# A change to a kernel

A Trainium2 kernel in raw Bass. Each change is traced through the code before it is run; then its result is given, and at the end why.

## The inputs

From the reference program:

~~~python
D_MODEL = 1024
BATCH = 1
SEQ = 512
DEPTH = 1
HEAD_DIM = 64
PLE_DIM = 256
RMS_EPS = 1e-6
DIL_HEADS = 8
DIL_PATTERNS = ((128, 1), (512, 4), (2048, 16))
DIL_BLOCK = 128
NSA_HEADS = 8
NSA_KV_HEADS = 2
CMP_BLOCK = 32
CMP_STRIDE = 16
CMP_HIDDEN = 256
SLC_BLOCK = 64
SLC_TOP_N = 16
SLC_FORCE = 1e9
WIN_SIZE = 512
WIN_BLOCK = 128
NSA_Q_CHUNK = 64
N_EXPERTS = 64
TOP_K = 8
N_GROUPS = 8
TOP_GROUPS = 4
EXPERT_HIDDEN = 256
SHARED_HIDDEN = 256
ROUTED_SCALE = 2.5
MOE_BLOCK = 256
A_WIDTH = DIL_HEADS * HEAD_DIM
B_WIDTH = NSA_HEADS * HEAD_DIM
KV_WIDTH = NSA_KV_HEADS * HEAD_DIM
IN_SIZES = (A_WIDTH, A_WIDTH, A_WIDTH, B_WIDTH, KV_WIDTH, KV_WIDTH, KV_WIDTH, KV_WIDTH, KV_WIDTH, KV_WIDTH, 3 * NSA_HEADS, D_MODEL, D_MODEL)
IN_COLS = sum(IN_SIZES)
kernel_name = "hybrid_dilated_nsa_moe_block"
~~~

The reference program's inputs, by name, type and shape:

~~~text
x: float32 [1, 512, 1024]
p: float32 [1, 1, 512, 256]
g_mix: float32 [1, 1024]
w_in: float32 [1, 1024, 4888]
cmp_pos_k: float32 [1, 32, 64]
cmp_w1_k: float32 [1, 2048, 256]
cmp_b1_k: float32 [1, 256]
cmp_w2_k: float32 [1, 256, 64]
cmp_pos_v: float32 [1, 32, 64]
cmp_w1_v: float32 [1, 2048, 256]
cmp_b1_v: float32 [1, 256]
cmp_w2_v: float32 [1, 256, 64]
w_branch_a: float32 [1, 512, 1024]
w_branch_b: float32 [1, 512, 1024]
w_out: float32 [1, 1024, 1024]
g_ffn: float32 [1, 1024]
w_router: float32 [1, 1024, 64]
router_bias: float32 [1, 64]
w_gate: float32 [1, 64, 1024, 256]
w_up: float32 [1, 64, 1024, 256]
w_down: float32 [1, 64, 256, 1024]
ws_gate: float32 [1, 1024, 256]
ws_up: float32 [1, 1024, 256]
ws_down: float32 [1, 256, 1024]
g_ple: float32 [1, 1024]
w_ple_gate: float32 [1, 1024, 1024]
w_ple: float32 [1, 256, 1024]
g_final: float32 [1024]
~~~

## The kernel

This version passes the check below. Parts that the changes do not touch are left out, as marked.

~~~python
from contextlib import ExitStack
import numpy as np
import concourse.bass as bass
from concourse import mybir
F32 = mybir.dt.float32
F32R = mybir.dt.float32r
I32 = mybir.dt.int32
BF16 = mybir.dt.bfloat16
ALU = mybir.AluOpType
ACT = mybir.ActivationFunctionType
AX_X = mybir.AxisListType.X
P = 128
S = 512
D = 1024
NT = S // P
KD = D // P
# ... lines 17 to 28 left out
NC = S // CMP_STRIDE - 1
NE = 64
NG = 8
EH = 256
CAP = 128
# ... lines 34 to 41 left out
WORK = 6600
# ... lines 43 to 67 left out
    for c, _ in WO:
# ... lines 69 to 120 left out
    return np.ascontiguousarray(np.concatenate([a for _, a in parts], axis=1).astype(np.float32)), place
def build(nc, a, dbg=None):
# ... lines 123 to 128 left out
    with ctx:
# ... lines 130 to 147 left out
        C = {k: cst[:, o:o + n] for k, (o, n) in place.items()}
# ... lines 149 to 160 left out
        bank = [ps(f"bank{i}", [P, 512]) for i in range(8)]
        def psv(i, *shape):
            n = int(np.prod(shape))
            v = bank[i][:, 0:n]
            if len(shape) == 2:
                return v.rearrange("p (a b) -> p a b", a=shape[0])
            return v
# ... lines 168 to 186 left out
        for n, (name, _) in enumerate(pieces):
# ... lines 188 to 196 left out
        for n, (name, _) in enumerate(pieces):
# ... lines 198 to 208 left out
        def rest_of_piece(buf, slot):
            nc.gpsimd.tensor_tensor(w6_hl[:, slot, 1], raw_at[buf], w6_hl[:, slot, 0].bitcast(F32), ALU.subtract).then_inc(s_split, 1)
# ... lines 211 to 343 left out
        def front_gpsimd(pool):
# ... lines 345 to 347 left out
            for n in range(2, N_ACT_HI):
                pool.wait_ge(s_w_hi, n + 1)
                rest_of_piece(buf_of[n], slot_at[n])
                if n == 2:
                    for t in range(NT):
                        pool.wait_ge(s_ms, t + 1)
                        nc.gpsimd.tensor_tensor(rr[:, t:t + 1], ms[:, t:t + 1], C["nhalf"][:, 0:1], ALU.pow).then_inc(s_rr, 1)
# ... lines 355 to 367 left out
        def front_tensor(pe):
            def part(f, j):
                v = products[f]
                out = bank_of(f)
                if j == 0 and f >= 4:
                    pe.wait_ge(F["evicted"], bank_before.get(f, f - 2) + 1)
# ... lines 374 to 400 left out
            def scores(i):
# ... lines 402 to 407 left out
                for t in range(NT) if u["br"] == 0 else (u["qt"],):
                    for hh in range(2):
                        rows = slice(64 * hh, 64 * hh + 64)
# ... lines 411 to 490 left out
        def front_vector(dve):
            def rest_first(n):
                dve.wait_ge(s_w_hi, n + 1)
                nc.vector.tensor_tensor(w6_hl[:, slot_at[n], 1], raw_at[buf_of[n]], w6_hl[:, slot_at[n], 0].bitcast(F32), ALU.subtract).then_inc(s_split, 1)
            rest_first(0)
            dve.wait_ge(s_g, 16)
            for k in range(KD):
# ... lines 498 to 501 left out
                nc.vector.scalar_tensor_tensor(out=x_hl[:, 1, k, :], in0=x_T[:, k, :], scalar=g_col[:, k:k + 1], in1=x_hl[:, 0, k, :].bitcast(F32),
                                               op0=ALU.mult, op1=ALU.subtract).then_inc(s_lo, 1)
# ... lines 504 to 561 left out
            def add_bias(i):
# ... lines 563 to 566 left out
                if u["br"] == 0:
# ... lines 568 to 576 left out
                    nc.vector.tensor_tensor(s4, s4, c_max.unsqueeze(3).to_broadcast([P, 2, NT, NC]), ALU.subtract).then_inc(s_c, 1)
# ... lines 578 to 612 left out
            for f in range(N_FIRST):
                if f == 4:
                    dve.wait_ge(s_hg, 1)
                    nc.vector.tensor_tensor(gn_hl[:, 1], gn_w, gn_hl[:, 0].bitcast(F32), ALU.subtract).then_inc(s_hg, 1)
# ... lines 617 to 642 left out
            for k in range(KD):
                dve.wait_ge(s_yhi, k + 1)
                nc.vector.tensor_tensor(x_hl[:, 1, k, :], yT[:, k, :], x_hl[:, 0, k, :].bitcast(F32), ALU.subtract).then_inc(s_ylo, 1)
        def front_scalar(act):
# ... lines 647 to 671 left out
            nc.scalar.activation(gates, psv(BT[0], NT, 24), ACT.Sigmoid).then_inc(s_hg, 1)
# ... lines 673 to 689 left out
            def copies(i):
# ... lines 691 to 693 left out
                for hh in range(2):
                    act.wait_ge(F["transposed"], 2 * i + hh + 1)
                    rows, n = (slice(0, NC), S) if u["br"] == 0 else (slice(0, P), n_of(u))
                    nc.scalar.copy(pT[rows, i % 2, hh, 0:n], bank[BT[hh]][rows, 0:n]).then_inc(F["copied"], 1)
# ... lines 698 to 724 left out
        def wk(n, *dims):
            v = work[:, at[0]:at[0] + n]
            at[0] += n
            if len(dims) == 2:
                return v.rearrange("p (a b) -> p a b", a=dims[0])
            if len(dims) == 3:
                return v.rearrange("p (a b c) -> p a b c", a=dims[0], b=dims[1])
            return v
# ... lines 733 to 750 left out
        NS = len(steps)
        LEAD = 8
        GROUPS = [list(range(g, min(g + 4, NS))) for g in range(0, NS, 4)]
        first_step, last_step = {}, {}
        for s, u in enumerate(steps):
            for r, _, _, _ in u:
                first_step.setdefault(r, s)
                last_step[r] = s
# ... lines 759 to 777 stand in the diff
        etab = wk(NOV).bitcast(I32)
        ntot = wk(1).bitcast(I32)
        q128 = wk(NOV)
        order = wk(NE).bitcast(I32)
        onehot = wk(NT * CAP // 2).bitcast(BF16).rearrange("p (a b) -> p a b", a=NT)
        listed, place4 = wk(4 * LIST, 4, LIST), wk(4)
        sg, hid = wk(EH), wk(EH)
        hT = wk(2 * CAP, 2, CAP)
# ... lines 786 to 788 left out
        sco, sel, selm, rep, wn, pos1 = (wk(NT * NE, NT, NE) for _ in range(6))
        wk16 = lambda n: wk(n // 2).bitcast(BF16)
        mask, smask = (wk16(NT * NE).rearrange("p (a b) -> p a b", a=NT) for _ in range(2))
        ones16, tri16, ident16 = (wk16(P) for _ in range(3))
        above, perm16, e_col16 = wk16(NE), wk16(NE), wk16(2)
        g8 = wk(NT * NG * 8, NT * NG, 8)
        gs, gm, gneg, rank = (wk(NT * NG, NT, NG) for _ in range(4))
        m8 = wk(NT * 8, NT, 8)
        wsum = wk(NT)
        cnt_sb = wk(P)
        keys, perm = (wk(NE) for _ in range(2))
        own_key, my_rank = wk(1), wk(1)
        wnT = wk(NT * P, NT, P)
        maskT = wk16(NT * P).rearrange("p (a b) -> p a b", a=NT)
        assert at[0] <= WORK, at[0]
        tile = C["slot"][:, 0:NOV]
# ... lines 805 to 807 left out
        shid = sb("shared_hidden", G0 + 6144, [P, NT, EH])
        shT = [sb(f"shared_hT{t}", o, [P, 2, P]) for t, o in enumerate((G0 + 7168, place["mfull"][0], place["mfull"][0] + 256, N0))]
        wsd = [sb("w_shared_down0", K0 + (at_moe + 7) // 8 * 8, [P, D]), sb("w_shared_down1", place["dist"][0], [P, D])]
# ... lines 811 to 817 stand in the diff
        gu_at = [X0, X0 + 6144, X0 + 12288, R0, G0, Y0]
        down_at = [X0 + 4096, X0 + 10240, X0 + 16384, R0 + 4096, G0 + 4096, K0 + WORK - 3072]
        raw = [sb(f"gate_up{b}", o, [P, 2, 2048])[:, :, :] for b, o in enumerate(gu_at)]
        Wd = [sb(f"down{b}", o, [P, 2, D])[:, :, :] for b, o in enumerate(down_at)]
        osb_t = sb("rows_out", G0 + 6144, [P, 2, D])
        osb = [osb_t[:, b, :] for b in range(2)]
        xgT = sb("xgT", K0 + WORK - 1024, [P, KD, CAP])[:, :, :]
        xg_t = sb("xg", X0 + 18432, [P, 2, D])
        xg = [xg_t[:, b, :] for b in range(2)]
        cn = ("gu_half sig merged_pe merged mt_hi mt_lo wo_done h_done ms rr xn stored xt_done xt_dve xt_act r_done listing_pe listing_act listing_dve listing_pool "
              "gu_done silu hid hT_pe hT dn_done dn_out tables").split()
        M = {n: sem("m_" + n) for n in cn}
        LISTING = {}
        for engine, done in (("pe", "counts maskT_pe wnT_pe sorted sorted_too pos_pe before_pe offs_pe"), ("act", "sco maskT wnT part0 part1 part2"),
                             ("pool", "rest0 rest1"), ("dve", "mask wn cnt_sb perm perm32 smask order over_pe over")):
# ... lines 833 to 839 left out
        dn = "oh list idx xt_pe x_in gu silu hid hT_pe hT dn o_dve o_act".split()
        E = {n: sem("e_" + n) for n in dn}
        s_xz = sem("s_xz")
        BL, BX, BH, BT2, BO = 0, (1, 2), 3, 4, (5, 6)
# ... lines 844 to 855 stand in the diff
                dve.wait_ge(E["list"], s if s > 4 else s - 1)
            pieces = []
# ... lines 858 to 862 left out
            for r, row, n, at_ in pieces:
                last = nc.vector.tensor_tensor(hot_of(s)[:, :, row:row + n], C["slot"][:, at_:at_ + n].unsqueeze(1).to_broadcast([P, NT, n]),
                                               posm[:, r, :].unsqueeze(2).to_broadcast([P, NT, n]), ALU.is_equal)
            last.then_inc(E["oh"], 1)
        def take_lists(dve, g, src):
            n, to = len(GROUPS[g]), slice(GROUPS[g][0], GROUPS[g][-1] + 1)
            dve.wait_ge(E["list"], to.stop)
            nc.vector.tensor_copy(listed[:, 0:n, :], src[:, 0:LIST * n].rearrange("p (s c) -> p s c", s=n))
            dve.drain()
            nc.vector.scalar_tensor_tensor(out=place4[:, 0:n], in0=listed[:, 0:n, 0], scalar=float(S), in1=listed[:, 0:n, 1], op0=ALU.add, op1=ALU.add)
            nc.vector.tensor_tensor(listed[:, 0:n, 3], listed[:, 0:n, 3], listed[:, 0:n, 4], ALU.add)
            dve.drain()
            nc.vector.tensor_copy(idx[:, to], place4[:, 0:n])
            nc.vector.scalar_tensor_tensor(out=dst[:, to], in0=place4[:, 0:n], scalar=8.0, in1=listed[:, 0:n, 2], op0=ALU.mult, op1=ALU.add)
            nc.vector.tensor_tensor(wts[:, to], listed[:, 0:n, 3], listed[:, 0:n, 5], ALU.add).then_inc(E["idx"], 1)
        def gather(pool, s):
# ... lines 879 to 881 left out
            nc.gpsimd.indirect_dma_start(out=xg[s % 2], out_offset=None, in_=xn2_d,
                                         in_offset=bass.IndirectOffsetOnAxis(ap=idx[:, s:s + 1], axis=0),
                                         bounds_check=S - 1, oob_is_err=False).then_inc(xg_f[s % 2], 16)
        def load_gate_up(sp, e, r):
            sp.dma_start(raw[slot_of[r]].rearrange("p i n -> p (i n)"), a["w_gate_up"][e]).then_inc(s_raw[slot_of[r]], 16)
        def load_down(sp, e, r):
            sp.dma_start(Wd[slot_of[r]], a["w_down"][0].rearrange("e (p c) n -> e p c n", c=2)[e]).then_inc(s_wd[slot_of[r]], 16)
        def middle_sync(sp):
# ... lines 890 to 898 left out
            sp.dma_start(wsd[1][:, :], a["ws_down"][0, P:2 * P, :]).then_inc(s_wsd, 16)
            sp.wait_ge(s_split, WO_PIECE + KD)
# ... lines 901 to 910 stand in the diff
        def middle_gpsimd(pool):
            for n in range(WM_PIECE + 5, WO_PIECE + KD):
                pool.wait_ge(s_w_hi, N_ACT_HI + n - WM_PIECE - 4)
                rest_of_piece(buf_of[n], SLOT_OF[n - WM_PIECE])
            for t in range(NT):
                pool.wait_ge(M["ms"], t + 1)
                nc.gpsimd.tensor_tensor(xpart[:, 4 + t:5 + t], xpart[:, t:t + 1], C["nhalf"][:, 0:1], ALU.pow).then_inc(M["rr"], 1)
            pool.wait_ge(M["wo_done"], 4 * NT)
            for b in range(2):
                nc.gpsimd.memset(xg[b], 0.0).then_inc(s_xz, 1)
            for c in range(2):
                pool.wait_ge(*LISTING["part%d" % c])
                nc.gpsimd.tensor_tensor(wn, wn, weight_part(c), ALU.subtract).then_inc(M["listing_pool"], 1)
# ... lines 924 to 927 left out
        def shared_transposes(pe, t):
            pe.wait_ge(M["hid"], t + 1)
            for c in range(2):
                last = nc.tensor.transpose(bank[7 * (t // 2)][:, (t % 2) * 256 + c * P:(t % 2) * 256 + (c + 1) * P], shid[:, t, c * P:(c + 1) * P], ident)
            last.then_inc(M["hT_pe"], 1)
        def shared_turned(act, t):
            act.wait_ge(M["hT_pe"], 2 * (t // 2) + 2)
            nc.scalar.copy(shT[t][:, :, :], bank[7 * (t // 2)][:, (t % 2) * 256:(t % 2) * 256 + 256].rearrange("p (c n) -> p c n", c=2)).then_inc(M["hT"], 1)
# ... lines 936 to 952 left out
        def middle_tensor(pe):
# ... lines 954 to 965 left out
            def out_proj(t, q, chunks_=range(KD)):
# ... lines 967 to 972 left out
                if k == KD - 1:
                    last.then_inc(M["wo_done"], 1)
# ... lines 975 to 990 left out
            def shared_up(t, ks=range(KD)):
                for k in ks:
                    last = nc.tensor.matmul(bank[t][:, :], xn2T[:, k, t * P:(t + 1) * P], wsg[:, k, :, :],
                                            start=k == 0, stop=k == KD - 1)
                if k == KD - 1:
                    last.then_inc(M["gu_done"], 1)
                elif (t, k) == (3, 3):
                    last.then_inc(M["gu_half"], 1)
# ... lines 999 to 1021 left out
            shared_up(0, range(1))
# ... lines 1023 to 1031 stand in the diff
            for t in range(NT):
                last = nc.tensor.matmul(bank[7][:, 128:128 + NE], ones16, mask[:, t, :], start=t == 0, stop=t == NT - 1)
            last.then_inc(M["listing_pe"], 1)
# ... lines 1035 to 1044 stand in the diff
                nc.tensor.matmul(bank[7][:, 192 + t * NE:192 + (t + 1) * NE], maskT[0:NE, t, :], perm16[0:NE, :], start=True, stop=True)
            nc.tensor.matmul(bank[7][0:1, 448:512], e_col16[0:NE, 0:1], perm16[0:NE, :], start=True, stop=True).then_inc(M["listing_pe"], 1)
# ... lines 1047 to 1057 left out
            last.then_inc(M["listing_pe"], 1)
            pe.wait_ge(*LISTING["order"])
# ... lines 1060 to 1077 stand in the diff
            nc.tensor.matmul(bank[4][:, 384:448], novT[0:NE, :], C["tri64"][0:NE, :], start=True, stop=True)
            nc.tensor.matmul(bank[4][:, 448:512], novT[0:NE, :], ident[0:NE, 0:NE], start=True, stop=True).then_inc(M["listing_pe"], 1)
        def middle_scalar(act):
# ... lines 1081 to 1097 left out
            act.wait_ge(M["wo_done"], NT)
# ... lines 1099 to 1122 left out
            nc.scalar.copy(weight_part(0), psv(5, NT, NE)).then_inc(M["listing_act"], 1)
# ... lines 1124 to 1126 left out
            for t in range(NT):
                act.wait_ge(M["gu_done"], t + 1)
                nc.scalar.activation(shid[:, t, :], bank[t][:, 0:EH], ACT.Silu, scale=xpart[:, 4 + t:5 + t]).then_inc(M["silu"], 1)
            for t in range(2):
                shared_turned(act, t)
        def middle_vector(dve):
            def rest_of_m(k):
                dve.wait_ge(M["mt_hi"], k + 1)
                nc.vector.tensor_tensor(m_lo[:, k, :].rearrange("p (t n) -> p t n", t=NT), mT[:, k, :].rearrange("p (t n) -> p t n", t=NT),
                                        m_hi[:, :, k, :].bitcast(F32), ALU.subtract).then_inc(M["mt_lo"], 1)
# ... lines 1137 to 1145 left out
            rest_of_m(KD - 1)
            dve.wait_ge(s_xagain, 16)
# ... lines 1148 to 1155 stand in the diff
            def turned_rows(t):
                dve.wait_ge(M["xt_done"], t + 1)
                nc.vector.tensor_tensor(xn2T[:, 0:4, t * P:(t + 1) * P], psv(4, 4, P), g2_col[:, 0:4].unsqueeze(2).to_broadcast([P, 4, P]),
                                        ALU.mult).then_inc(M["xt_dve"], 1)
            for t in range(NT):
                if t:
                    turned_rows(t - 1)
                dve.wait_ge(M["wo_done"], 2 * NT + 2 * t + 2)
# ... lines 1164 to 1183 left out
            before = C["before8"].rearrange("p (a b) -> p a b", a=NG).unsqueeze(1).to_broadcast([P, NT, NG, NG])
# ... lines 1185 to 1218 left out
            nc.vector.tensor_tensor(wn, wn, wsum.unsqueeze(2).to_broadcast([P, NT, NE]), ALU.mult).then_inc(M["listing_dve"], 1)
# ... lines 1220 to 1226 left out
            nc.vector.scalar_tensor_tensor(out=above[0:NE], in0=keys[0:NE], scalar=own_key[0:NE], in1=C["ones"][0:NE, 0:NE],
                                           op0=ALU.is_gt, op1=ALU.mult)
            dve.drain()
            nc.vector.tensor_reduce(my_rank[0:NE], above[0:NE], axis=AX_X, op=ALU.add)
            dve.drain()
            nc.vector.tensor_scalar(perm16[0:NE], C["slot"][0:NE, 0:NE], my_rank[0:NE], None, ALU.is_equal).then_inc(M["listing_dve"], 1)
            nc.vector.tensor_scalar(perm[0:NE], C["slot"][0:NE, 0:NE], my_rank[0:NE], None, ALU.is_equal)
            nc.vector.tensor_scalar(above[0:NE], C["slot"][0:NE, 0:NE], my_rank[0:NE], None, ALU.is_ge).then_inc(M["listing_dve"], 1)
# ... lines 1235 to 1238 left out
            nc.vector.tensor_scalar(pos1, psv(6, NT, NE), 1.0, None, ALU.add)
            dve.drain()
            nc.vector.tensor_tensor(rep, pos1, smask, ALU.mult)
# ... lines 1242 to 1248 stand in the diff
                if s == 1:
                    dve.wait_ge(*LISTING["part0"])
                    nc.vector.tensor_scalar(beyond[0:NE, 0:P], bank[5][0:NE, 256:256 + P], C["cap_col"][0:NE], None, ALU.subtract).then_inc(M["listing_dve"], 1)
            take_lists(dve, 0, bank[4][:, 256:256 + 4 * LIST])
            def shared_rows(t):
                dve.wait_ge(M["silu"], t + 1)
                nc.vector.scalar_tensor_tensor(out=shid[:, t, :], in0=bank[t][:, EH:2 * EH], scalar=xpart[:, 4 + t:5 + t], in1=shid[:, t, :],
                                               op0=ALU.mult, op1=ALU.mult).then_inc(M["hid"], 1)
# ... lines 1257 to 1301 left out
        last6 = [slot_of[r] for r in load_order[-6:]]
# ... lines 1303 to 1321 left out
        assert x_last == last_step[load_order[NE - 4]] == NS - 3 and last_step[load_order[NE - 3]] == NS - 2
# ... lines 1323 to 1328 left out
        part = small[:, 96:112]
        half_sums = small[:, 112:128]
        WG_ORDER = (6, 7, 0, 1, 2, 3, 4, 5)
        def rest_of_gate(n):
            k = WG_ORDER[n]
            nc.vector.wait_ge(T["w_hi"], n + 1)
            nc.vector.scalar_tensor_tensor(out=wg_lo[k], in0=wg_raw[k], scalar=gpk[:, k:k + 1], in1=wg_hi[k].bitcast(F32),
                                           op0=ALU.mult, op1=ALU.subtract).then_inc(T["w_lo"], 1)
        def gathered_transposes(half, src, s):
            rows = src.rearrange("q (p k) -> q k p", k=KD)
# ... lines 1339 to 1350 stand in the diff
            for c in range(2):
                last = nc.tensor.transpose(bank[BT2][:, c * P:(c + 1) * P], rows[:, c, :], ident)
            last.then_inc(s["hT_pe"], 1)
        def down_products(wd, s):
# ... lines 1355 to 1358 left out
            last.then_inc(s["dn"], 1)
        def step_down_products(s):
            for i in range(2):
                for c in range(2):
                    for r, row, n, _ in steps[s]:
                        rows = slice(row, row + n)
                        last = nc.tensor.matmul(bank[BO[i]][rows, :], hT[:, c, rows], Wd[slot_of[r]][:, c, i * 512:(i + 1) * 512],
                                                start=c == 0, stop=c == 1)
            last.then_inc(E["dn"], 1)
        def experts_sync(sp):
            expert = {}
            def number(x):
                r = load_order[x]
                expert[x] = sp.value_load(order[0:1, r:r + 1], min_val=0, max_val=NE - 1)
            def half_of_gate_up(x, i):
                slot = slot_of[load_order[x]]
                sp.dma_start(raw[slot][:, i, :], a["w_gate_up"][expert[x]][:, 2048 * i:2048 * (i + 1)]).then_inc(s_raw[slot], 16)
# ... lines 1376 to 1378 left out
            number(3)
            load_gate_up(sp, expert[3], load_order[3])
            for x in IN_HALVES:
                number(x)
                load_down(sp, expert[x], load_order[x])
            sp.wait_ge(M["gu_half"], 1)
            for x in IN_HALVES:
                half_of_gate_up(x, 0)
            sp.wait_ge(E["list"], 4)
            sp.dma_start(wsd[0][:, :], a["ws_down"][0, 0:P, :]).then_inc(s_wsd, 16)
            load_down(sp, expert[3], load_order[3])
# ... lines 1390 to 1396 stand in the diff
                    sp.wait_ge(E["gu"], last_step[before[r]] + 1)
                    load_gate_up(sp, expert[x], r)
                else:
                    sp.wait_ge(E["dn"], last_step[before[r]] + 1)
                    load_down(sp, expert[x], r)
            x_of = {x: last_step[r] for x, r in enumerate(load_order)}
            sp.wait_ge(E["gu"], x_of[NE - 6] + 1)
# ... lines 1404 to 1407 left out
            sp.wait_ge(E["gu"], x_of[NE - 4] + 1)
            for g, k, n in ((2, 6, 2), (0, 0, 4), (1, 4, 2)):
                if g == 1:
                    sp.wait_ge(E["dn"], x_of[NE - 4] + 1)
# ... lines 1412 to 1425 left out
        def experts_tensor(pe):
# ... lines 1427 to 1430 left out
            def list_rows(n):
                pe.wait_ge(E["oh"], n + 1)
                o = LIST * (n % 8)
                list_products(n, bank[BL][:, o:o + LIST])
            def down(s):
                pe.wait_ge(E["hT"], s + 1)
                for r, _, _, _ in steps[s]:
                    if first_step[r] == s:
                        pe.wait_ge(s_wd[slot_of[r]], landed_at[r])
                if s:
                    pe.wait_ge(E["o_dve"], s)
                    pe.wait_ge(E["o_act"], s)
# ... lines 1443 to 1470 stand in the diff
                        for t in range(NT):
                            last = nc.tensor.transpose(bank[BX[c]][:, t * P:(t + 1) * P], prow[:, t, c * P:(c + 1) * P], ident)
                    last.then_inc(T["turned"], 1)
                if s:
                    down(s - 1)
                pe.wait_ge(E["hid"], s + 1)
                hidden_transposes(E)
            down(NS - 1)
        def experts_vector(dve):
            def rows_in(s):
                dve.wait_ge(E["xt_pe"], 2 * s + 2)
                nc.vector.tensor_copy(xgT[:, 4:8, :], psv(BX[1], 4, P)).then_inc(E["x_in"], 1)
            def rows_out(s):
                dve.wait_ge(E["dn"], s + 1)
                if s >= 2:
                    dve.wait_ge(stored[s % 2], 16 * (s // 2))
# ... lines 1487 to 1496 stand in the diff
                if s + 1 < NS:
                    rows_in(s + 1)
                if s >= 2 and n < NS and n == GROUPS[n // 4][-1]:
                    o = 4 * LIST * (n // 4 % 2)
                    take_lists(dve, n // 4, bank[BL][:, o:o + 4 * LIST])
                if s:
                    rows_out(s - 1)
                for v in shared_in.get(s, []):
# ... lines 1505 to 1511 left out
            rows_out(NS - 1)
        def experts_scalar(act):
            def rows_in(s):
                act.wait_ge(E["xt_pe"], 2 * s + 1)
                nc.scalar.copy(xgT[:, 0:4, :], psv(BX[0], 4, P)).then_inc(E["x_in"], 1)
            def rows_out(s):
                act.wait_ge(E["dn"], s + 1)
# ... lines 1519 to 1521 left out
            def round_gate(k):
# ... lines 1523 to 1534 stand in the diff
                    rows_out(s - 1)
                act.wait_ge(E["hT_pe"], s + 1)
                nc.scalar.copy(hT, psv(BT2, 2, P)).then_inc(E["hT"], 1)
            act.wait_ge(s_gpk, 16)
            act.wait_ge(E["gu"], x_last + 1)
# ... lines 1540 to 1544 left out
            rows_out(NS - 1)
            act.wait_ge(E["dn"], NS - 1)
            for k in range(6):
                round_gate(k)
        V = {n: sem("v_" + n) for n in "dve pe xg gate_up silu down stored".split()}
        OH, IDX, XT_IN, HID, HT_IN, O_ACT = range(1, 7)
        LISTED, XT_OUT, GU, HT_OUT, DN = 1, 3, 4, 5, 6
        for n in ("xt_pe", "hT_pe", "dn"):
            V[n] = V["pe"]
# ... lines 1554 to 1560 stand in the diff
            with sp.If(more > 0):
                sp.wait_ge(E["gu"], NS)
                sp.wait_ge(E["dn"], NS)
                with sp.Fori(0, more) as j:
                    r = sp.value_load(etab[0:1, bass.ds(j, 1)], min_val=0, max_val=NE - 1)
                    e = sp.value_load(order[0:1, bass.ds(r, 1)], min_val=0, max_val=NE - 1)
                    sp.dma_start(raw[last6[4]].rearrange("p i n -> p (i n)"), a["w_gate_up"][e]).then_inc(V["gate_up"], 16)
                    sp.dma_start(Wd[last6[4]], a["w_down"][0].rearrange("e (p c) n -> e p c n", c=2)[e]).then_inc(V["down"], 16)
                    sp.wait_ge(V["stored"], 16 * j + 16)
                    sp.sem_inc(s_tick3, 1)
        def overflow_gpsimd(pool):
            pool.wait_ge(M["tables"], 2)
            more = pool.value_load(ntot[0:1, 0:1], min_val=0, max_val=NOV)
            with pool.If(more > 0):
                for b in range(2):
                    pool.wait_ge(stored[b], 16 * ((NS + 1 - b) // 2))
                with pool.Fori(0, more) as j:
                    pool.wait_ge(V["dve"], 6 * j + IDX)
                    pool.sem_inc(s_tick2, 1)
                    pool.indirect_dma_start(out=xg[0], out_offset=None, in_=xn2_d,
                                            in_offset=bass.IndirectOffsetOnAxis(ap=idx_v, axis=0),
# ... lines 1582 to 1584 left out
                    pool.indirect_dma_start(out=rows_d, out_offset=bass.IndirectOffsetOnAxis(ap=dst_v, axis=0),
                                            in_=osb[0], in_offset=None, bounds_check=8 * S - 1, oob_is_err=False).then_inc(V["stored"], 16)
                    pool.wait_ge(V["stored"], 16 * j + 16)
        def overflow_tensor(pe):
            pe.wait_ge(M["tables"], 2)
            more = pe.value_load(ntot[0:1, 0:1], min_val=0, max_val=NOV)
            with pe.If(more > 0):
                pe.wait_ge(E["o_dve"], NS)
                pe.wait_ge(E["o_act"], NS)
                pe.wait_ge(E["idx"], len(GROUPS))
                pe.wait_ge(T["turned_sb"], 2)
                with pe.Fori(0, more) as j:
# ... lines 1597 to 1603 stand in the diff
                    gathered_transposes(1, xg[0], V)
# ... lines 1605 to 1611 stand in the diff
                    pe.wait_ge(V["dve"], 6 * j + HT_IN)
                    pe.wait_ge(V["down"], 16 * j + 16)
                    down_products(Wd[last6[4]], V)
                    pe.wait_ge(V["dve"], 6 * j + O_ACT)
        def overflow_vector(dve):
            dve.wait_ge(M["tables"], 2)
            more = dve.value_load(ntot[0:1, 0:1], min_val=0, max_val=NOV)
            with dve.If(more > 0):
                dve.wait_ge(E["list"], NS)
                for b in range(2):
                    dve.wait_ge(stored[b], 16 * ((NS + 1 - b) // 2))
                with dve.Fori(0, more) as j:
                    r = dve.value_load(etab[0:1, bass.ds(j, 1)], min_val=0, max_val=NE - 1)
                    nc.vector.tensor_scalar(slotq, C["slot"], q128[:, bass.ds(j, 1)], None, ALU.add)
                    dve.drain()
                    nc.vector.tensor_tensor(onehot, slotq.unsqueeze(1).to_broadcast([P, NT, CAP]),
                                            posm[:, r, :].unsqueeze(2).to_broadcast([P, NT, CAP]), ALU.is_equal).then_inc(V["dve"], 1)
# ... lines 1629 to 1643 left out
                    nc.vector.tensor_tensor(hid, hid, bank[BH][:, EH:2 * EH], ALU.mult).then_inc(V["dve"], 1)
                    dve.wait_ge(V["pe"], 6 * j + HT_OUT)
                    nc.vector.tensor_copy(hT, psv(BT2, 2, P)).then_inc(V["dve"], 1)
# ... lines 1647 to 1651 left out
        def overflow_scalar(act):
            act.wait_ge(M["tables"], 2)
            more = act.value_load(ntot[0:1, 0:1], min_val=0, max_val=NOV)
            with act.If(more > 0):
                act.wait_ge(E["hT_pe"], NS)
                with act.Fori(0, more) as j:
                    act.wait_ge(V["pe"], 6 * j + GU)
                    nc.scalar.activation(hid, bank[BH][:, 0:EH], ACT.Silu).then_inc(V["silu"], 1)
# ... lines 1660 to 1662 left out
        def tail_sync(sp):
            for b in range(2):
                sp.wait_ge(stored[b], 16 * ((NS + 1 - b) // 2))
            sp.wait_ge(E["dn"], NS)
# ... lines 1667 to 1689 left out
        def tail_gpsimd(pool):
            def root(t, o, name):
# ... lines 1692 to 1697 left out
                nc.gpsimd.tensor_tensor(part[:, o + 4 + t:o + 5 + t], part[:, o + t:o + t + 1], C["nhalf"][:, 0:1], ALU.pow).then_inc(T["rr" + name], 1)
# ... lines 1699 to 1702 left out
        def tail_tensor(pe):
            pe.wait_ge(T["turned_sb"], 2)
            pe.wait_ge(E["o_dve"], NS)
            pe.wait_ge(E["o_act"], NS)
# ... lines 1707 to 1745 left out
        def tail_scalar(act):
# ... lines 1747 to 1751 left out
            def halves(t):
                if t >= 2:
                    act.wait_ge(T["mm"], 8 + 2 * (t - 1))
                for half in range(2):
                    act.wait_ge(T["turned"], 1 + 2 * t + half + 1)
                    nc.scalar.copy(x3[t % 2][:, 0, 4 * half:4 * half + 4, :], psv(BX3[t % 2][half], 4, P)).then_inc(T["x_hi"], 1)
# ... lines 1758 to 1764 left out
            def sigmoids(t, halves_of=(0, 1)):
                act.wait_ge(T["rr"], t + 1)
                for i in halves_of:
# ... lines 1768 to 1770 left out
                    nc.scalar.activation(sigt[t % 2][:, i * 512:(i + 1) * 512], bank[BG[t % 2][i]][:, :], ACT.Sigmoid, scale=part[:, 4 + t:5 + t]).then_inc(T["sig"], 1)
# ... lines 1772 to 1789 left out
        def tail_vector(dve):
# ... lines 1791 to 1817 left out
            def rests(t):
                for half in range(2):
                    dve.wait_ge(T["x_hi"], 2 * t + half + 1)
                    ks = slice(4 * half, 4 * half + 4)
                    nc.vector.tensor_tensor(x3[t % 2][:, 1, ks, :], psv(BX3[t % 2][half], 4, P), x3[t % 2][:, 0, ks, :].bitcast(F32), ALU.subtract).then_inc(T["x_lo"], 1)
# ... lines 1823 to 1849 left out
        with nc.Block() as block:
            @block.sync
            def _(sp):
# ... lines 1853 to 1858 left out
            def _(pool):
# ... lines 1860 to 1865 left out
            def _(pe):
# ... lines 1867 to 1872 left out
            def _(dve):
# ... lines 1874 to 1879 left out
            def _(act):
# ... lines 1881 to 1885 left out
def dump(nc, s, dst, src):
    with nc.Block() as block:
        @block.sync
        def _(sp):
            sp.dma_start(dst, src).then_inc(s, 16)
            sp.wait_ge(s, 16)
_INS = ["x", "p", "g_ffn", "w_router", "router_bias", "w_down", "ws_down", "g_ple", "w_ple_gate", "w_ple", "g_final"]
_LAID_OUT = ["x", "g_mix", "w_in", "cmp_pos_k", "cmp_w1_k", "cmp_b1_k", "cmp_w2_k", "cmp_pos_v", "cmp_w1_v", "cmp_b1_v", "cmp_w2_v", "w_branch_a", "w_branch_b", "w_out"]
def kernel(**inputs):
# ... lines 1895 to 1897 left out
    arrays = {"in_" + n: np.ascontiguousarray(inputs[n]) for n in _INS}
    arrays["in_cst"] = constants()[0]
# ... lines 1900 to 1906 stand in the diff
    r = run_bass_kernel_spmd(nc, [arrays], core_ids=[0])
    return r.results[0]["out_0"]
~~~

## The check

Each version is built for the chip and then run in the instruction-level simulator with its race detector on. The run must end, and the outputs must be finite and agree with the reference within bounds. A version can fail by a data race, a semaphore race, a deadlock, NaN or inf, wrong values, a read of memory that it has not written, or a refusal by the build. The simulator fills memory that was never written with NaN and refuses most reads of bytes that still belong to an earlier tile.

## Change 1, to the kernel above

~~~diff
--- before.py
+++ after.py
@@ -759,19 +759,20 @@
         load_order = list(range(NPRE)) + sorted((r for r in first_step if r >= NPRE), key=lambda r: (first_step[r], steps[first_step[r]].index([v for v in steps[first_step[r]] if v[0] == r][0])))
         BUFFER = [1, 2, 3, 5, 0, 4]
         IN_HALVES = (4, 5)
+        HALF_STEPS = 4
         slot_of, landed_at, landed_gu, before, holder = {}, {}, {}, {}, {}
         for x, r in enumerate(load_order):
             v = x if x < NSLOT else min(holder, key=lambda i: (last_step[holder[i]], i))
             if v in holder:
                 before[r] = holder[v]
             landed_at[r] = 16 + (landed_at[before[r]] if r in before else 0)
-            landed_gu[r] = (32 if x in IN_HALVES else 16) + (landed_gu[before[r]] if r in before else 0)
+            landed_gu[r] = (32 if x in IN_HALVES or r in before and last_step[before[r]] < HALF_STEPS else 16) + (landed_gu[before[r]] if r in before else 0)
             slot_of[r], holder[v] = BUFFER[v], r
         loads = sorted([(last_step[before[r]], 0, x, "gate_up") for x, r in enumerate(load_order) if r in before]
                        + [(last_step[before[r]] + 1, 1, x, "down") for x, r in enumerate(load_order) if r in before])
         posm = wk(NE * NT, NE, NT)
         LIST = 6
-        tokw = wk(NE * NT * LIST // 2).bitcast(BF16).rearrange("p (a b c) -> p a b c", a=NE, b=NT)
+        tokw = wk(NE * NT * LIST // 2).bitcast(BF16).rearrange("p (c t e) -> p c t e", c=LIST, t=NT)
         wts = wk(NS)
         idx = wk(NS).bitcast(I32)
         dst = wk(NS).bitcast(I32)
@@ -811,7 +812,8 @@
         assert at_moe + 8 + D <= WORK - 3072
         shared_in = {s: [(s // 2, s % 2, 7)] for s in range(2 * NT)}
         shared_order = [v for s in range(2 * NT) for v in shared_in[s]]
-        lists_in = {0: [4, 5, 6], 1: [7, 8, 9]}
+        LISTS_IN = {0: ([4], [5], [6], [7]), 1: ([8], [], [9], [])}
+        lists_in = lambda s: LISTS_IN.get(s, ([], [], [s + LEAD] if s + LEAD < NS else [], []))
         jcmp = sb("overflow_ends", place["dist"][0], [P, 16, NE])[:, :, :]
         beyond, novT = small[:, 128:384], small[:, 384:512]
         ovs, nov, oven, rank2, rank3 = (small[:, o:o + n] for o, n in ((512, NE), (576, NE), (128, NE), (192, NOV), (224, NOV)))
@@ -844,12 +846,12 @@
         def hot_of(s):
             return onehot_too if s in (1, 3) else onehot
         def weight_part(c):
-            return tokw[:, :, :, 3 + c].rearrange("p e t -> p t e")
+            return tokw[:, 3 + c, :, :]
         def list_products(s, out):
             for r, row, n, _ in steps[s]:
                 rows = slice(row, row + n)
                 for t in range(NT):
-                    last = nc.tensor.matmul(out[rows, :], hot_of(s)[:, t, rows], tokw[:, r, t, :], start=t == 0, stop=t == NT - 1)
+                    last = nc.tensor.matmul(out[rows, :], hot_of(s)[:, t, rows], tokw[:, :, t, r], start=t == 0, stop=t == NT - 1)
             last.then_inc(E["list"], 1)
         def one_hot(dve, s):
             if s >= 2:
@@ -901,10 +903,11 @@
             load_gate_up(sp, 2, 2)
             load_down(sp, 2, 2)
             for t in range(NT):
+                if t == NT - 1:
+                    sp.wait_ge(M["wo_done"], 4 * NT)
+                    load_gate_up(sp, 0, 0)
                 sp.wait_ge(M["xn"], t + 1)
                 sp.dma_start(xn2_d[t * P:(t + 1) * P, :], y[:, t, :]).then_inc(M["stored"], 16)
-            sp.wait_ge(M["wo_done"], 4 * NT)
-            load_gate_up(sp, 0, 0)
             load_down(sp, 0, 0)
             load_gate_up(sp, 1, 1)
             load_down(sp, 1, 1)
@@ -1023,9 +1026,12 @@
             router(3)
             shared_up(0, range(1, KD))
             pe.wait_ge(M["h_done"], 2 * NT)
-            others = [(t, k) for k in range(4) for t in range(1, NT)]
-            for t, k in others[:3]:
-                shared_up(t, (k,))
+            others = [(t, k) for k in range(4) for t in range(1, NT)] + [(t, k) for t in range(1, NT) for k in range(4, KD)]
+            def more_of_shared(n):
+                for t, k in others[:n]:
+                    shared_up(t, (k,))
+                del others[:n]
+            more_of_shared(4)
             pe.wait_ge(*LISTING["mask"])
             for t in range(NT):
                 nc.tensor.matmul(bank[7][0:NE, 0:P], mask[:, t, :], ones16, start=t == 0, stop=t == NT - 1)
@@ -1035,10 +1041,12 @@
             for t in range(NT):
                 last = nc.tensor.matmul(bank[6][0:NE, t * P:(t + 1) * P], mask[:, t, :], ident16, start=True, stop=True)
             last.then_inc(M["listing_pe"], 1)
+            more_of_shared(1)
             pe.wait_ge(*LISTING["wn"])
             for t in range(NT):
                 last = nc.tensor.transpose(bank[4][0:NE, t * P:(t + 1) * P], wn[:, t, :], ident)
             last.then_inc(M["listing_pe"], 1)
+            more_of_shared(1)
             pe.wait_ge(*LISTING["perm"])
             pe.wait_ge(*LISTING["maskT"])
             for t in range(NT):
@@ -1060,18 +1068,17 @@
             for t in range(NT):
                 last = nc.tensor.matmul(bank[7][:, t * NE:(t + 1) * NE], maskT[0:NE, t, :], above[0:NE, :], start=True, stop=True)
             last.then_inc(M["listing_pe"], 1)
-            for t, k in others[3:8]:
-                shared_up(t, (k,))
+            more_of_shared(4)
             def list_rows(s):
                 pe.wait_ge(E["oh"], s + 1)
                 list_products(s, bank[4][:, 256 + LIST * s:256 + LIST * s + LIST])
             pe.wait_ge(*LISTING["part2"])
-            for s in range(4):
+            for s in range(2):
                 list_rows(s)
-            for t, k in others[8:]:
-                shared_up(t, (k,))
-            for t in range(1, NT):
-                shared_up(t, range(4, KD))
+            more_of_shared(1)
+            for s in range(2, 4):
+                list_rows(s)
+            more_of_shared(len(others))
             for t in range(2):
                 shared_transposes(pe, t)
             pe.wait_ge(*LISTING["over"])
@@ -1148,8 +1155,8 @@
             dve.wait_ge(s_g2, 32)
             for v16, v in ((ones16, C["ones"]), (tri16, C["tri"]), (ident16, ident), (e_col16[:, 0:1], C["e_col"])):
                 nc.vector.tensor_copy(v16, v)
-            nc.vector.tensor_copy(tokw[:, :, :, 0], C["tok_a"].unsqueeze(1).to_broadcast([P, NE, NT]))
-            nc.vector.tensor_copy(tokw[:, :, :, 1], C["tok_b"].unsqueeze(1).to_broadcast([P, NE, NT]))
+            nc.vector.tensor_copy(tokw[:, 0], C["tok_a"].unsqueeze(2).to_broadcast([P, NT, NE]))
+            nc.vector.tensor_copy(tokw[:, 1], C["tok_b"].unsqueeze(2).to_broadcast([P, NT, NE]))
             for t in range(NT):
                 dve.wait_ge(M["wo_done"], NT + t + 1)
                 nc.vector.tensor_tensor(h[:, t, 0:512], h[:, t, 0:512], bank[t][:, :], ALU.add).then_inc(M["h_done"], 1)
@@ -1242,7 +1249,7 @@
             dve.drain()
             nc.vector.tensor_scalar(posm.rearrange("p e t -> p t e"), rep, 1.0, None, ALU.subtract)
             dve.wait_ge(*LISTING["before_pe"])
-            nc.vector.tensor_scalar(tokw[:, :, :, 2].rearrange("p e t -> p t e"), psv(7, NT, NE), 1.0, None, ALU.subtract)
+            nc.vector.tensor_scalar(tokw[:, 2], psv(7, NT, NE), 1.0, None, ALU.subtract)
             dve.drain()
             for s in range(4):
                 one_hot(dve, s)
@@ -1339,12 +1346,14 @@
             for k in range(4 * half, 4 * half + 4):
                 last = nc.tensor.transpose(bank[BX[half]][:, (k % 4) * P:(k % 4 + 1) * P], rows[:, k, :], ident)
             last.then_inc(s["xt_pe"], 1)
-        gate_up = [v.rearrange("p i (k n) -> p i k n", k=KD) for v in raw]
+        gate_up = [v.rearrange("p a (k i n) -> p (a k) i n", i=2, n=EH) for v in raw]
         def gate_up_products(s):
             for k in range(KD):
                 for r, row, n, _ in steps[s]:
                     rows = slice(row, row + n)
-                    last = nc.tensor.matmul(bank[BH][rows, :], xgT[:, k, rows], gate_up[slot_of[r]][:, :, k, :], start=k == 0, stop=k == KD - 1)
+                    last = nc.tensor.matmul(bank[BH][rows, :], xgT[:, k, rows], gate_up[slot_of[r]][:, k, :, :], start=k == 0, stop=k == KD - 1)
+                if k == KD // 2 - 1 and s < HALF_STEPS:
+                    last.then_inc(M["gu_half"], 1)
             last.then_inc(E["gu"], 1)
         def hidden_transposes(s):
             rows = hid.rearrange("q (p c) -> q c p", c=2)
@@ -1390,7 +1399,24 @@
             sp.wait_ge(M["gu_done"], NT)
             for x in IN_HALVES:
                 half_of_gate_up(x, 1)
-            for _, _, x, what in loads:
+            for s in range(HALF_STEPS):
+                freed = [x for p, phase, x, what in loads if p == s and what == "gate_up"]
+                for x in freed:
+                    number(x)
+                for i in range(2):
+                    if i == 0:
+                        sp.wait_ge(M["gu_half"], s + 2)
+                    else:
+                        sp.wait_ge(E["gu"], s + 1)
+                    for x in freed:
+                        half_of_gate_up(x, i)
+                for p, phase, x, what in loads:
+                    if p == s and what == "down":
+                        sp.wait_ge(E["dn"], p)
+                        load_down(sp, expert[x], load_order[x])
+            for p, _, x, what in loads:
+                if p < HALF_STEPS:
+                    continue
                 r = load_order[x]
                 if what == "gate_up":
                     number(x)
@@ -1443,28 +1469,26 @@
                 step_down_products(s)
             pe.wait_ge(M["hid"], 3)
             move_rows(0)
-            pe.wait_ge(M["hid"], NT)
+            for t in range(2, NT):
+                shared_transposes(pe, t)
             pe.wait_ge(M["hT"], 2)
             for s in range(NS):
                 pe.wait_ge(E["x_in"], 2 * s + 2)
                 for r, _, _, _ in steps[s]:
                     if first_step[r] == s:
                         pe.wait_ge(s_raw[slot_of[r]], landed_gu[r])
-                now = lists_in.get(s, [s + LEAD] if s + LEAD < NS else [])
-                for n in now[:-2]:
-                    list_rows(n)
+                behind_first, behind_turned, behind_rows, behind_shared = lists_in(s)
                 gate_up_products(s)
-                if s == 0:
-                    for t in range(2, NT):
-                        shared_transposes(pe, t)
-                for n in now[-2:-1]:
+                for n in behind_first + behind_turned:
                     list_rows(n)
                 if s + 1 < NS:
                     move_rows(s + 1)
-                for n in now[-1:]:
+                for n in behind_rows:
                     list_rows(n)
                 for v in shared_in.get(s, []):
                     shared_down(pe, *v)
+                for n in behind_shared:
+                    list_rows(n)
                 if s == NS - 1:
                     pe.wait_ge(s_prow, 16)
                     for c in range(2):
@@ -1487,10 +1511,10 @@
                 nc.vector.tensor_scalar(osb[s % 2][:, 0:512], bank[BO[0]][:, :], wts[:, s:s + 1], None, ALU.mult).then_inc(E["o_dve"], 1)
             rows_in(0)
             for s in range(NS):
-                for n in lists_in.get(s, [s + LEAD] if s + LEAD < NS else []):
+                if s == 1:
+                    take_lists(dve, 1, bank[BL][:, 4 * LIST:8 * LIST])
+                for n in [n for part in lists_in(s) for n in part]:
                     one_hot(dve, n)
-                    if s < 2 and n == GROUPS[n // 4][-1]:
-                        take_lists(dve, n // 4, bank[BL][:, 4 * LIST * (n // 4 % 2):4 * LIST * (n // 4 % 2) + 4 * LIST])
                 n = s + LEAD
                 dve.wait_ge(E["silu"], s + 1)
                 nc.vector.tensor_tensor(hid, sg, bank[BH][:, EH:2 * EH], ALU.mult).then_inc(E["hid"], 1)
@@ -1523,12 +1547,11 @@
                 act.wait_ge(s_wg[2 if k >= 6 else k // 4], 16)
                 nc.scalar.activation(wg_hi[k], wg_raw[k], ACT.Copy, scale=gpk[:, k:k + 1]).then_inc(T["w_hi"], 1)
             rows_in(0)
+            for t in range(2, NT):
+                shared_turned(act, t)
             for s in range(NS):
                 act.wait_ge(E["gu"], s + 1)
                 nc.scalar.activation(sg, bank[BH][:, 0:EH], ACT.Silu).then_inc(E["silu"], 1)
-                if s == 0:
-                    for t in range(2, NT):
-                        shared_turned(act, t)
                 if s + 1 < NS:
                     rows_in(s + 1)
                 if s:
@@ -1554,7 +1577,7 @@
         s_tick2, s_tick3, s_tick5 = sem("s_tick2"), sem("s_tick3"), sem("s_tick5")
         slotq, w_v, idx_v, dst_v = sg[:, 0:CAP], sg[:, CAP:CAP + 1], sg[:, CAP + 1:CAP + 2].bitcast(I32), sg[:, CAP + 2:CAP + 3].bitcast(I32)
         listed1, place1 = listed[:, 0, :], place4[:, 0:2]
-        wgu = raw[last6[4]].rearrange("p i (k n) -> p i k n", k=KD)
+        wgu = gate_up[last6[4]]
         def overflow_sync(sp):
             sp.wait_ge(M["tables"], 2)
             more = sp.value_load(ntot[0:1, 0:1], min_val=0, max_val=NOV)
@@ -1597,7 +1620,7 @@
                     r = pe.value_load(etab[0:1, bass.ds(j, 1)], min_val=0, max_val=NE - 1)
                     pe.wait_ge(V["dve"], 6 * j + OH)
                     for t in range(NT):
-                        last = nc.tensor.matmul(bank[BL][:, 0:LIST], onehot[:, t, :], tokw[:, r, t, :], start=t == 0, stop=t == NT - 1)
+                        last = nc.tensor.matmul(bank[BL][:, 0:LIST], onehot[:, t, :], tokw[:, :, t, bass.ds(r, 1)], start=t == 0, stop=t == NT - 1)
                     last.then_inc(V["pe"], 1)
                     pe.wait_ge(V["xg"], 16 * j + 16)
                     gathered_transposes(0, xg[0], V)
@@ -1605,7 +1628,7 @@
                     pe.wait_ge(V["dve"], 6 * j + XT_IN)
                     pe.wait_ge(V["gate_up"], 16 * j + 16)
                     for k in range(KD):
-                        last = nc.tensor.matmul(bank[BH][:, :], xgT[:, k, :], wgu[:, :, k, :], start=k == 0, stop=k == KD - 1)
+                        last = nc.tensor.matmul(bank[BH][:, :], xgT[:, k, :], wgu[:, k, :, :], start=k == 0, stop=k == KD - 1)
                     last.then_inc(V["pe"], 1)
                     pe.wait_ge(V["dve"], 6 * j + HID)
                     hidden_transposes(V)
@@ -1900,7 +1923,7 @@
     arrays["in_g_ffn_col"] = np.ascontiguousarray(np.asarray(inputs["g_ffn"])[0].reshape(KD, P).T)
     arrays.update({"in_" + n: np.ascontiguousarray(v) for n, v in layouts(inputs).items()})
     arrays["in_ws_gate_up"] = np.stack([np.asarray(inputs[n])[0].reshape(KD, P, EH).transpose(1, 0, 2) for n in ("ws_gate", "ws_up")], axis=2).reshape(P, -1)
-    arrays["in_w_gate_up"] = np.concatenate([np.asarray(inputs[n]).reshape(NE, P, KD * EH) for n in ("w_gate", "w_up")], axis=2)
+    arrays["in_w_gate_up"] = np.stack([np.asarray(inputs[n]).reshape(NE, P, KD, EH) for n in ("w_gate", "w_up")], axis=3).reshape(NE, P, -1)
     a = {n[3:]: nc.dram_tensor(n, v.shape, mybir.dt.from_np(v.dtype), kind="ExternalInput").ap() for n, v in arrays.items()}
     a["out"] = nc.dram_tensor("out_0", (1, S, D), F32, kind="ExternalOutput").ap()
     build(nc, a)
~~~

### Trace

1. The hunks, in order.
- Tables: `HALF_STEPS = 4`. `landed_gu` gives 32 to a replacement whose predecessor ends before step 4. `tokw` goes from [P, e, t, c] to [P, c, t, e].
- `LISTS_IN` splits the list products of steps 0 and 1 into four places.
- `weight_part`, `list_products`: new indexing.
- `middle_sync`: `load_gate_up(sp, 0, 0)` moves ahead of the last store of `y`.
- `middle_tensor`: `more_of_shared` spreads `shared_up` over banks 1-3.
- `middle_vector`: `tokw[:, 0]`, `[:, 1]`, `[:, 2]`.
- `gate_up` view becomes (k, i, n). `gate_up_products` also increments `gu_half`.
- `experts_sync`: half loads for steps 0-3.
- `experts_tensor`: transposes 2, 3 (bank 7) go before the loop; lists are reordered.
- `experts_vector`: `take_lists(1)` opens step 1. `experts_scalar`: `shared_turned(2, 3)` goes before the loop.
- Overflow: `tokw` with `bass.ds`, new `wgu`. Host: `in_w_gate_up` is stacked.

2. Weight layout. The host stacks (NE, P, KD, EH) on axis 3, giving (NE, P, KD, 2, EH): per partition, k steps 512 floats, i steps 256. `raw` is [P, 2, 2048]; `"p a (k i n) -> p (a k) i n"` with i=2, n=256 makes k=4 inside each a. Strides are a 2048 and k 512, and 4*512 = 2048, so (a k) merges to one dimension of 8. `gate_up[slot][:, k, :, :]` is 512 contiguous columns, gate first and up second. Silu reads `bank[BH][:, 0:EH]` and the product reads `EH:2 * EH`. Row p*8+k still matches `"q (p k) -> q k p"`. `wgu` takes the same view, defined earlier in `build`. The values agree.

3. `tokw`. Size is 6*4*64 either way. `C["tok_a"]` as [P, NT] with `unsqueeze(2)` broadcasts to [P, NT, NE], the shape of `tokw[:, 0]`. `tokw[:, 2]` takes `psv(7, NT, NE)`. `weight_part(c)` is [P, NT, NE], as the ScalarE copy from `psv(5, NT, NE)` and the Pool subtraction need. `tokw[:, :, t, r]` is six bf16 values at step 256, along the partition. Does PE accept that? The moving operand is in SBUF, element aligned, and dimension 0 alone names partitions, which is the rule the Trainium skill gives in SBUF, "An operand's partitions come from dim 0 alone".

4. Overflow operand: `tokw[:, :, t, bass.ds(r, 1)]` is [P, 6, 1] against an output [P, 6]. Would differing ranks be refused? `bank[BH][rows, :]`, rank 2, already pairs with a rank-3 moving operand [P, 2, 256] in `gate_up_products`, so ranks need not match; both free sizes here are 6. `r` is PE's own `value_load`.

5. Moved load of expert 0. `slot_of[0]` = `BUFFER[0]` = 1, bytes at X0+6144..X0+10240 in words. The wait `M["wo_done"] >= 16` now stands before the load. What is lost is the wait `xn >= 4`. Could something still read there? Pool's `memset(xg[b])` at X0+18432 depends on the same `wo_done` only, so the X area is free by then in that part at least. Placement of `y` and `xn2T` is left out; slot 5 at `Y0` hints that `y` is elsewhere. No cycle: `wo_done` comes from PE products that precede the last normalisation.

6. `more_of_shared`. `others` has 12 pairs with k<4, then 12 with k>=4. Calls take 4+1+1+4+1 = 11, then the remainder, starting with (3,3). All k<4 products, including t=0 from the earlier `shared_up(0, ...)`, precede (3,3), so `gu_half` = 1 still means that the first halves are read. Each bank 1-3 gets k=0..7 in order with `start` only at k=0. `gu_done` comes t=1, 2, 3 after t=0. Interleaved work writes banks 4, 6, 7; no zero region is shared.

7. Lists in the middle. PE: lists 0, 1, one shared product, lists 2, 3. DVE's `one_hot(2)` waits `list >= 1` and `one_hot(3)` waits 2; both are reached before PE needs `oh` 3 and 4. It closes.

8. `gu_half` as a counter. Increments: (3,3) gives 1; step s, k=3, gives s+2 for s=0..3, up to 5. All are PE matmuls, which the Trainium skill (TensorE) says complete in program order. SP waits 1, then 2, 3, 4, 5. No other increment can satisfy an earlier wait. The k=7 `last` carries `E["gu"]`, a different instruction.

9. Half loads. At `gu_half >= s+2`, every r of step s has finished k=0..3, because k is the outer loop; half 0 of `raw` is exactly k=0..3. Half 1 follows `gu >= s+1`. Each half adds 16, and `landed_gu` counts 32 for the same predicate `last_step[before] < HALF_STEPS`. PE waits for the full sum, and the predecessor's total was already waited for before its products, so partial counts cannot pass. Downs: p = last+1 and the wait is `dn >= p`, equal to the old `last_step + 1`. A down with p=4 stays in the remaining loop, its number set in iteration 3.

10. SP against PE. Iteration s ends in `dn >= s`, meaning `down(s-1)`, which PE does at the end of step s. That needs downs issued at iteration s-1 or before. Step s+1 may need the gate_up freed at s, issued before that `dn` wait. No cycle, and the order equals the old sort (gate_up before down for the same p).

11. Step 0 lists. PE: products, lists 4, 5, `move_rows(1)`, list 6, `shared_down(0,0)`, list 7, then the wait for `hid`. DVE: `one_hot(4)` waits list 3; 5 waits 5; 6 waits 6; 7 waits 7, and only then the hidden product. List 6 stands before list 7 on PE and needs only `oh` 7. `move_rows(1)` needs `x_in` of step 0, already given by `rows_in(0)` on both engines. So DVE is freed before PE waits for `hid`.

12. Step 1 and later. DVE's `take_lists(1)` waits `list >= 8`, met by list 7 in step 0, and reads bank 0 columns 24:48. List 8 writes the same bank: does it collide? It waits `oh >= 9`, incremented by `one_hot(8)`, issued after the take and its drains. List 9 waits for `one_hot(9)`, behind list 8. At s=3, n=11, the take waits 12 and list 11 is already enabled; list 12 needs `one_hot(12)` of step 4, behind the take.

13. Transposes 2 and 3. `shared_transposes` waits `hid` 3 and 4, so the removed `hid >= NT` is carried by t=3, protecting bank 3 before the products. Bank 7's printed DVE reads (`psv(7, NT, NE)`) precede `take_lists(0)` and so `hid`, which closes those. ACT's `shared_turned(2)` waits `hT_pe >= 4`, after `rows_in(0)`, which needs only `move_rows(0)`; PE does both transposes before waiting `x_in`. No deadlock.

14. Is bank 7 overwritten by `shared_down(0, 0)` while ACT reads it? Its wait is in left-out lines. In the earlier order, nothing printed between those copies and `shared_down` ordered them either, so the order has to come from that helper, which is not altered; ACT now copies even earlier. `shT[3]` at `N0` is written earlier than before; other users of `N0` are not printed. `shid` shares bytes with `osb[0]`, first written after `dn` 1, later than the transposes.

15. Weighing. No printed line gives a failure. The riskiest new access is the half-0 load into a slot still in use, closed by `sp.wait_ge(M["gu_half"], s + 2)` with k outermost. What remains is unseen aliasing at X0+6144 and `N0`. The forecast is a pass.

Verdict before the run: it passes the check (chance of passing: 82 in 100).

### Result

The version passed the check. It also gave the right result on a Trainium2 chip.

## Why change 1 passed

A near version failed with a data race:

~~~text
PsumBankConflict: PSUM bank conflict (core 0): PE WRITE(bank0) and the earlier DVE READ(bank0) both use PSUM bank 0, partitions 0-31, and nothing orders them: the earlier instruction is DVE instruction #702 and engine PE is only synchronized with DVE instructions through #701.
Prior Instruction I-10387 : DVE TensorCopy wait:S[e_list]>=8 out=[dt.float32@sb_work_54_set+1530:[[6600, 128], [1, 24]]] in=[dt.float32@bank0_set+24:[[512, 128], [1, 24]]] 
[cut]
~~~

From that version to this one:

~~~diff
--- before.py
+++ after.py
@@ -1512,8 +1512,8 @@
             rows_in(0)
             for s in range(NS):
+                if s == 1:
+                    take_lists(dve, 1, bank[BL][:, 4 * LIST:8 * LIST])
                 for n in [n for part in lists_in(s) for n in part]:
                     one_hot(dve, n)
-                if s == 1:
-                    take_lists(dve, 1, bank[BL][:, 4 * LIST:8 * LIST])
                 n = s + LEAD
                 dve.wait_ge(E["silu"], s + 1)
~~~

The place that could most easily have broken is the read of the second group of lists from bank 0, while PE goes on writing later lists there.

`take_lists(dve, 1, bank[BL][:, 4 * LIST:8 * LIST])` reads columns 24 to 47. PE enters the product of list n through `pe.wait_ge(E["oh"], n + 1)`, so lists 8 and 9 need `oh` 9 and 10. In this version the take opens step 1. Both increments come from `one_hot(8)` and `one_hot(9)`, which DVE issues after the copy and its `dve.drain()`, so PE's wait covers the read.

The near version took the lists after both one-hots. Its message names the copy, `wait:S[e_list]>=8` with input `bank0_set+24`, as DVE #702, and says that PE is synchronized only through #701. #701 is likely the last instruction of `one_hot(9)`. The PE write is not named; it is likely list 9, since `dve.wait_ge(E["list"], s if s > 4 else s - 1)` makes `one_hot(9)` wait for list 8. Disjoint columns do not help: the Trainium skill ("PSUM — Partial Sum Buffer") says to guard by bank and quadrant. Whether the near version collides on a chip was not run.

The starting kernel took this group straight after `one_hot(7)`, before `one_hot(8)`.

The trace in hindsight. Step 12 decided it: it asked whether list 8 collides with the take and closed this with `oh >= 9`; it also put list 9 behind `one_hot(9)`, the likely racer in the near version.

Step 6 is incomplete at "Interleaved work writes banks 4, 6, 7": the ScalarE copy from `psv(5, NT, NE)` suggests that PE also fills bank 5 in left-out lines. Banks 1 to 3 stay separate all the same.

Step 5 is wrong that Pool's `memset(xg[b])` depends on "the same `wo_done` only": in Pool's program it also stands behind `pool.wait_ge(M["ms"], t + 1)` for all four t, so it does not show what `wo_done` alone frees, and that "the X area is free" stayed a guess. Step 14 left `N0` and the wait before `shared_down` to left-out lines. Step 11 relied on the unprinted `move_rows`. The pass and the correct chip result show no fault from these. Whether the inputs enter the overflow loop of step 4 is not shown.

To carry over. When a PSUM read is moved among semaphore increments that admit the next PE writes to the same bank, check that the read is issued before the increment each such write waits for, even where the columns differ.
